# A change to a kernel

A Trainium2 kernel in raw Bass for eight cores. Each change is traced through the code before it is run; then its result is given, and at the end why.

## The inputs

From the reference program:

~~~python
D_MODEL = 1024
BATCH = 1
SEQ = 512
DEPTH = 2
CHUNK = 64
EPS = 1e-6
N_A_LAYERS = DEPTH // 2
N_B_LAYERS = DEPTH - N_A_LAYERS
SSM_EXPAND = 2
D_INNER = SSM_EXPAND * D_MODEL
SSM_HEAD_DIM = 64
N_SSM_HEADS = D_INNER // SSM_HEAD_DIM
N_SSM_GROUPS = 8
HEADS_PER_GROUP = N_SSM_HEADS // N_SSM_GROUPS
D_STATE = 128
SSM_CONV = 4
D_CONV_CH = D_INNER + 2 * N_SSM_GROUPS * D_STATE
D_IN_PROJ = D_INNER + D_CONV_CH + N_SSM_HEADS
ATT_HEAD_DIM = 64
N_Q_HEADS = D_MODEL // ATT_HEAD_DIM
N_KV_HEADS = 4
Q_PER_KV = N_Q_HEADS // N_KV_HEADS
Q_DIM = N_Q_HEADS * ATT_HEAD_DIM
KV_DIM = N_KV_HEADS * ATT_HEAD_DIM
WINDOW = 128
WINDOW_CHUNKS = WINDOW // CHUNK
D_FF = 2816
FFN_CONV = 3
kernel_name = "yoco_mamba2_swa_sink_convffn"
~~~

## The kernel

This version passes the check below. Parts that the changes do not touch are left out, as marked.

~~~python
from contextlib import ExitStack
import numpy as np
import concourse.bass as bass
from concourse import mybir
from concourse.alu_op_type import AluOpType as ALU
F32, F32R = mybir.dt.float32, mybir.dt.float32r
ACT = mybir.ActivationFunctionType
AX_X = mybir.AxisListType.X
EXP_SET = "natural_log_exp_and_others"
P = 128
CORES = 8
DM, SEQ, EPS = 1024, 512, 1e-6
KT = DM // P
# ... lines 14 to 17 left out
FT = DFF // P
CH = 64
# ... lines 20 to 23 left out
OUT = CH
NQ = OUT + 2
PAD = P - NQ
NV = 3 * CH
NU = NV + 2
HALO = 4
NC_ = NU + HALO
W0, WC0, V0, Q0T = SEQ - NU, SEQ - NC_, SEQ - NV, SEQ - NQ
L2 = 3 * SC - W0
CS0 = 2 * SC - 1
NCS, CW = SEQ - CS0, W0 - CS0
OUT_K = DI // P
GROUP_SLABS = 6
N_IN = NG * GROUP_SLABS
OUT0 = N_IN
# ... lines 39 to 57 stand in the diff
    if _n == MORE0:
        _order = [RING + i for i in range(MORE)] + _order
    _place = _order.pop(0)
    _held = [m for m in range(_n) if PLACES[m][0] == _place]
    PLACES.append((_place, _held[-1] if _held else None, len(_held) + 1))
    _order.append(_place)
_cols, _n = {}, 0
for _name, _count in (("a_pre", KT), ("a_conv", 4 * 32), ("a_convb", 32), ("a_gate", OUT_K), ("a_post", KT),
                      ("kvn", KT), ("b_kv", 4), ("b_pre", KT), ("b_q", KT), ("b_o", KT), ("b_post", KT),
                      ("f_pre", 2 * KT), ("f_conv", 2 * 3 * 2 * FT), ("f_convb", 2 * 2 * FT), ("f_post", 2 * KT)):
# ... lines 68 to 76 left out
class Steps:
# ... lines 78 to 84 left out
    def link(self, ins):
        self.done(ins)
        self.wait()
# ... lines 88 to 90 left out
def col(k, name, i):
    return k.par[:, COL[name] + i:COL[name] + i + 1]
def sp_program(k, sp):
    def slab(n):
        place, before, _ = PLACES[n]
        if before is not None and split_order(before) is not None:
            sp.wait_ge(*k.lo_ready(before))
        elif before is not None:
            sp.wait_ge(k.slab_used, before + 1)
        elif n == MORE0:
            sp.wait_ge(k.slab_used, N_IN)
        sp.dma_start(k.raw[place], k.d_slabs[n * P:(n + 1) * P, :]).then_inc(k.raw_loaded[place], 16)
# ... lines 103 to 108 left out
    slab(0)
    x_tiles(1, 2)
    slab(1)
    x_tiles(3, 4)
    slab(2)
# ... lines 114 to 120 left out
    for n in range(3, U0):
        slab(n)
# ... lines 123 to 125 left out
    sp.dma_start(k.rows[:, :], k.d_rows.to_broadcast([OUT, DM])).then_inc(k.late_loaded, 16)
    for n in range(U0, N_SLABS):
        slab(n)
# ... lines 129 to 133 left out
def pool_program(k, pool):
    pool.memset(k.ones[:, :], 1.0).then_inc(k.ones_set, 1)
    pool.wait_ge(k.ones_set, 1)
    pool.affine_select(out=k.ident[:, :], in_=k.ones[:, :], compare_op=ALU.is_equal, fill=0.0,
# ... lines 138 to 147 left out
    pool.wait_ge(k.slab_used, U0)
    pool.memset(k.o2[:, :, NQ:P], 0.0).then_inc(k.padded, 1)
    pool.memset(k.hs1[:, :, NQ:P], 0.0).then_inc(k.padded, 1)
    add_squares(0, NU)
    add_squares(1, NV)
# ... lines 153 to 156 left out
def pe_program(k, pe):
    ps = k.ps
# ... lines 159 to 161 left out
    def full(n, c, bank):
        wh, wl = parts(n, c)
        pe.matmul(ps[:, bank, :], wh, k.hs[:, c, 0, :], start=(c == 0), stop=False)
        pe.matmul(ps[:, bank, :], wh, k.hs[:, c, 1, :], start=False, stop=False)
        return pe.matmul(ps[:, bank, :], wl, k.hs[:, c, 0, :], start=False, stop=(c == KT - 1))
    def window(n, c, bank):
# ... lines 168 to 170 left out
        return pe.matmul(ps[:, bank, 0:src.shape[1]], weights(n, c), src, start=(c == 0), stop=(c == KT - 1))
    def slab_ready(n):
        if split_order(n) is not None:
            pe.wait_ge(*k.lo_ready(n))
        else:
            place, _, held = PLACES[n]
            pe.wait_ge(k.raw_loaded[place], 16 * held)
    def weights(n, c, w=P):
        return k.raw[PLACES[n][0]][:, c * w:(c + 1) * w]
    def slab(n, bank, block):
        slab_ready(n)
        for c in range(KT):
            last = block(n, c, bank)
        last.then_inc(k.slab_used, 1)
    def first_slabs(jobs, parts_done, base, also=None, skew=0, lead=0):
        for step in range(KT + lead + skew * (len(jobs) - 1)):
            if step < KT:
                pe.wait_ge(parts_done, base + step + 1)
            if also:
                also(step)
            for j, (n, bank, block) in enumerate(jobs):
                c = step - lead - skew * j
                if not 0 <= c < KT:
                    continue
                if c == 0:
                    slab_ready(n)
                last = block(n, c, bank)
                if c == KT - 1:
                    last.then_inc(k.slab_used, 1)
    pe.wait_ge(k.ones_set, 1)
    pe.wait_ge(k.consts_ready, 2)
    def keep_clock(n, bank=7, at=0):
        for _ in range(n):
            last = pe.matmul(ps[:, bank, at:at + P], k.ones[:, :], k.ones[:, :], start=True, stop=True)
        return last
    def ssd_1(g):
# ... lines 207 to 213 left out
        for j in range(2):
            for c in range(4):
                t = slice(c * SC, (c + 1) * SC)
                last = pe.transpose(ps[:, 5 + j, t], k.xt[p][:, j, t], k.ident[:, :])
            last.then_inc(k.xtok_ready, 1)
        pe.wait_ge(k.xbc_done, g * 4 + 3)
        for c in range(3):
            t = slice(c * SC, (c + 1) * SC)
            last = pe.transpose(ps[:, 7, t], k.bt[p][:, t], k.ident[:, :])
# ... lines 223 to 244 left out
    def ssd_4(g):
        pe.wait_ge(k.state_done, g + 1)
        for j, bank in enumerate((7, 4)):
            for c, t in enumerate((slice(0, L2), slice(L2, NU))):
                last = pe.matmul(ps[:, bank, t], k.hst[:, c, j * P:(j + 1) * P], k.ct[g % 2][:, t], start=True, stop=True)
# ... lines 250 to 253 left out
    def token_columns():
        pe.wait_ge(k.dtw_done, 1)
        for c in range(4):
            for i, src in enumerate((k.dt_, k.cs, k.dtw)):
                last = pe.transpose(ps[:, 4, c * 96 + i * NH:c * 96 + (i + 1) * NH], src[:, c * SC:(c + 1) * SC], k.ident[0:NH, 0:NH])
        last.then_inc(k.tok_ready, 1)
    def in_proj_group(G):
        g = G - 1
        for j in range(GROUP_SLABS if G < NG else 2):
            n = G * GROUP_SLABS - 2 + j
            if n < GROUP_SLABS:
                slab(n, FIRST_BANKS[n], window)
# ... lines 266 to 274 left out
            slab(n, j % 3, window if j in (0, 1, 5) else full)
# ... lines 276 to 287 left out
    def with_first_slabs(step):
        if step < KT:
            w = slice(step * NH, (step + 1) * NH)
            if step == 0:
                pe.wait_ge(k.wdt_lo_done, 1)
            pe.matmul(ps[0:NH, 3, :], k.wdt_hi[:, w], k.hs[:, step, 0, :], start=(step == 0), stop=False)
            pe.matmul(ps[0:NH, 3, :], k.wdt_hi[:, w], k.hs[:, step, 1, :], start=False, stop=False)
            last = pe.matmul(ps[0:NH, 3, :], k.wdt_lo[:, w], k.hs[:, step, 0, :], start=False, stop=(step == KT - 1))
        if step == KT - 1:
            last.then_inc(k.dt_ready, 1)
        if step == SUM_STEP:
            pe.wait_ge(k.sq_added, KT)
            pe.matmul(ps[:, 6, :], k.ones[:, :], k.acc[:, :], start=True, stop=True).then_inc(k.sums_ready, 1)
    keep_clock(WARM[0])
    first_slabs([(j, FIRST_BANKS[j], full) for j in range(3)], k.lo_part_done, 0, with_first_slabs, 2, 1)
    slab(3, FIRST_BANKS[3], window)
    for G in range(1, NG + 1):
        in_proj_group(G)
    def out_part(kk, *ms):
        for m in ms:
            last = pe.matmul(ps[:, m, 0:NU], weights(OUT0 + kk, m), k.yn[:, kk, :], start=(kk == 0), stop=False)
        return last
    def slab_rows(n, src, width, start=False, order=range(KT), free={}):
        slab_ready(n)
        for m in order:
            if m in free:
                pe.wait_ge(k.u_done, free[m])
            last = pe.matmul(ps[:, m, 0:width], weights(n, m), src, start=start, stop=False)
        last.then_inc(k.slab_used, 1)
    def tail_rows(n, srcs, width):
        for j in range(2):
            slab_ready(n + j)
        for m in range(KT):
            for j in range(2):
                last = pe.matmul(ps[:, m, 0:width], weights(n + j, m), srcs[j], start=False, stop=(j == 1))
                if m == KT - 1 and j == 0:
                    last.then_inc(k.slab_used, 1)
            last.then_inc(k.mix_ready if m < KT - 1 else k.slab_used, 1)
    pe.wait_ge(k.xbc_scaled, 4 * NG)
    for kk in range(EARLY):
        slab_ready(OUT0 + kk)
        pe.wait_ge(k.yn_done, kk + 1)
        out_part(kk, 2)
    keep_clock(WARM[3], 4)
# ... lines 332 to 346 left out
    for kk in range(EARLY):
        out_part(kk, 3).then_inc(k.slab_used, 1)
# ... lines 349 to 358 left out
    def pre_squares(t, width):
        pe.wait_ge(k.bsq_added, t * (KT - 1) + KT - 1)
        pe.matmul(ps[:, 7, 0:width], k.ones[:, :], k.stream_sums[:, 0:width], start=True, stop=True).then_inc(k.sq_summed, 1)
    post_squares(0, NU)
    keep_clock(WARM[1], 7, 256).then_inc(k.warmed, 1)
    up = lambda n, c, bank: pe.matmul(ps[:, bank, 0:NU], weights(n, c), k.hs0[:, c, :], start=(c == 0), stop=(c == KT - 1))
    first_slabs([(U0 + j, j, up) for j in range(4)], k.part_done, 0, lambda step: step == KT and pre_squares(0, NU), 1)
    for p in range(2, FT):
        if p >= 3:
            pe.wait_ge(k.u_done, p - 2)
        for v in range(2):
            slab(U0 + 2 * p + v, 2 * (p % 3) + v, up)
    last_up = [2 * (p % 3) + v for p in range(FT - 3, FT) for v in range(2)]
    for kk in range(FT - 2):
        pe.wait_ge(k.f_prod_done, kk + 1)
        if kk == 0:
            slab_rows(D0, k.f0[:, 0, :], NV, True, (6, 7, *last_up), {last_up[2 * i]: FT - 2 + i for i in range(3)})
        else:
            slab_rows(D0 + kk, k.f0[:, kk, :], NV)
    pe.wait_ge(k.f_prod_done, FT)
    tail_rows(D0 + FT - 2, [k.f0[:, FT - 2 + j, :] for j in range(2)], NV)
# ... lines 380 to 428 stand in the diff
        for t in range(4):
            c = slice(t * NQ, (t + 1) * NQ)
            pe.transpose(ps[:, a, c], k.probs[u][:, t, 0:P], k.ident[0:NQ, 0:NQ])
            last = pe.transpose(ps[0:CH, b, c], k.probs[u][:, t, P:NV], k.ident[0:NQ, 0:NQ])
        last.then_inc(k.pt_ready, 1)
    def mix_values(u):
        kt, h = u // 2, u % 2
        pe.wait_ge(k.pta_done, u + 1)
        pe.wait_ge(k.ptb_done[kt], h + 1)
# ... lines 438 to 453 stand in the diff
                                 start=(j == 0), stop=(j == 3))
                if m == KT - 1:
# ... lines 456 to 472 stand in the diff
            last = pe.matmul(ps[:, bank, 0:NQ], k.ones[:, :], k.sqs[:, c, 0:NQ], start=(c == 0), stop=(c == KT - 1))
        if half:
            last.then_inc(k.sq1_summed, 1)
    sum_squares(k.osq_done, 0, 7)
    keep_clock(WARM[2], 2)
    sum_squares(k.osq_done, 1, 7)
    keep_clock(WARM[2], 2)
    for ct in range(CT1):
        if ct >= 3:
            pe.wait_ge(k.u1_done, ct - 2)
        for i in range(4):
            n = U1 + 4 * ct + i
            slab_ready(n)
            for c in range(KT):
                if n == U1 and c % 4 == 0:
                    pe.wait_ge(k.hs1_done, c // 4 + 1)
                last = pe.matmul(ps[:, ct % 3, i * P:(i + 1) * P], weights(n, c), k.hs1[:, c, :], start=(c == 0), stop=(c == KT - 1))
            last.then_inc(k.slab_used, 1)
# ... lines 491 to 493 left out
    def down_pair(p, ct):
        for e in range(2):
            last = pe.matmul(ps[OUT * e:OUT * e + OUT, 4 + ct, :], k.f1[:, 2 * p + e, :], weights(D1 + 2 * p + e, ct, 512),
                             start=(p == 0), stop=(p == FT // 2 - 1))
            if ct:
                last.then_inc(k.slab_used, 1)
        return last
    def pair_ready(p):
        pe.wait_ge(k.f1_prod_done, p + 1)
        slab_ready(D1 + 2 * p)
        slab_ready(D1 + 2 * p + 1)
    for p in range((FT - LATE) // 2):
        if p == 2:
            for c in range(KT):
                last = pe.transpose(ps[0:OUT, 6 + c // 4, (c % 4) * P:(c % 4 + 1) * P], k.h1[:, c, 2:NQ], k.ident[:, :])
# ... lines 509 to 519 left out
def act_program(k, act):
    ps = k.ps
    own = Steps(act, k.act_own)
    def high(G, j):
        n, i = G * GROUP_SLABS + j, 3 * G + j
        if i >= HALVES:
            act.wait_ge(k.slab_used, (i - HALVES) // 3 * GROUP_SLABS + (i - HALVES) % 3 + 1)
        place, _, held = PLACES[n]
        act.wait_ge(k.raw_loaded[place], 16 * held)
        act.activation(k.whi[i % HALVES][:, :], k.raw[place], ACT.Copy).then_inc(k.hi_act, 1)
    def rsqrt(out, src, scale=1.0 / DM):
        n = src.shape[0]
        own.link(act.activation(out, src, ACT.Ln, bias=k.eps[0:n, :], scale=scale))
        return act.activation(out, out, ACT.Exp, scale=-0.5)
# ... lines 534 to 536 left out
    for c in range(KT):
        act.wait_ge(k.x_loaded[c], 16)
        act.activation(k.hs[:, c, 0, :], k.h[:, c, :], ACT.Copy, scale=col(k, "a_pre", c)).then_inc(k.hi_part_done, 1)
        if c == 0:
            act.wait_ge(k.wdt_loaded, 16)
            act.activation(k.wdt_hi[:, :], k.wdt[:, :], ACT.Copy).then_inc(k.wdt_hi_done, 1)
# ... lines 543 to 551 left out
    rsqrt(k.rpre[:, :], ps[:, 6, :]).then_inc(k.rstd_done, 1)
    def softplus_steps():
# ... lines 554 to 556 left out
        own.link(act.activation(k.dtx[:, :], k.dta[:, :], ACT.Identity, bias=k.hpar[:, 0:1]))
        own.link(act.activation(k.dta[:, :], k.dtx[:, :], ACT.Abs))
        act.activation(k.dte[:, :], k.dta[:, :], ACT.Exp, scale=-1.0).then_inc(k.dt_exp, 1)
# ... lines 560 to 562 left out
        own.link(act.activation(k.dtl[:, :], k.dtu[:, :], ACT.Ln))
        act.activation(k.dtr[:, :], k.dtl[:, :], ACT.Exp, scale=-1.0).then_inc(k.dt_exp, 1)
    def decay_sums():
        act.wait_ge(k.cs_done, 4)
        act.dma_start(k.d_cs, k.cs[:, :]).then_inc(k.cs_stored, 16)
        for c in range(4):
            t = slice(c * SC, (c + 1) * SC)
            act.activation(k.dtw[:, t], k.cs[:, t], ACT.Exp, scale=-1.0, bias=k.cs[:, (c + 1) * SC - 1:(c + 1) * SC]).then_inc(k.dt_exp, 1)
    def load_cs(g):
        if g >= 2:
            act.wait_ge(k.ydiag_ready, g - 1)
        rows = k.d_cs[g * HG:(g + 1) * HG, CS0:SEQ].rearrange("(o h) t -> o h t", o=1)
        act.dma_start(k.csb[g % 2][:, :, :], rows.to_broadcast([P, HG, NCS])).then_inc(k.cs_loaded[g % 2], 16)
    def tap0(G, i):
# ... lines 577 to 581 left out
        act.activation(dst, src, ACT.Identity, bias=col(k, "a_convb", tile), scale=col(k, "a_conv", 3 * 32 + tile)).then_inc(k.tap0_done, 1)
# ... lines 583 to 598 left out
    def decays(g):
# ... lines 600 to 602 left out
        for hh in range(HG):
            h = g * HG + hh
            for c, t in ((2, slice(CW, CW + L2)), (3, slice(CW + L2, NCS))):
                own.done(act.activation(k.csb[g % 2][:, hh, t], k.csb[g % 2][:, hh, t], ACT.Relu,
                                        bias=k.tok[:, c * 96 + NH + h:c * 96 + NH + h + 1], scale=-1.0))
        for j in range(2):
            act.wait_ge(k.act_own, own.n - (0 if j else HG))
            m = k.csb[g % 2][:, 2 * j:2 * j + 2, CW:NCS]
            act.activation(m, m, ACT.Exp, scale=-1.0).then_inc(k.l_done, 1)
    def b_tokens(g):
# ... lines 613 to 615 left out
        act.activation(k.btok[:, :, :], ps[:, 7, 0:3 * SC].rearrange("p (c n) -> p c n", c=3), ACT.Copy).then_inc(k.btok_done, 1)
    def gate_copy(g):
# ... lines 618 to 620 left out
        act.activation(k.grstd[:, :], ps[:, 3, 0:NU], ACT.Copy).then_inc(k.gate_copied, 1)
    def gate_rstd(g):
        act.wait_ge(k.gate_copied, g + 1)
        rsqrt(k.grstd[:, :], k.grstd[:, :], scale=1.0 / (DI // NG)).then_inc(k.gate_rstd_done, 1)
# ... lines 625 to 687 left out
    def mix_squares(t, end, width):
        for m in range(KT):
            if m < KT - 1:
                act.wait_ge(k.mix_ready, (KT - 1) * t + m + 1)
            else:
                act.wait_ge(k.slab_used, end)
            act.activation(k.sqs[:, m, 0:width], ps[:, m, 0:width], ACT.Square).then_inc(k.bsq_done, 1)
        act.wait_ge(k.sq_summed, 2 * t + 1)
        rsqrt(k.rpost[:, 0:width], ps[:, 0, 256:256 + width]).then_inc(k.rstd_done, 1)
    def next_parts(t, name, off, dst, h0, width):
# ... lines 698 to 703 stand in the diff
    mix_squares(0, U0, NU)
    next_parts(0, "f_pre", 0, k.hs0, W0, NU)
    for p in range(FT):
        q = p % 2
        act.wait_ge(k.u_done, p + 1)
        if p >= 2:
            act.wait_ge(k.f_prod_done, p - 1)
        for v in range(2):
            tile = p + v * FT
            act.activation(k.cv[q][:, v, :], k.u[q][:, v, 2:NU], ACT.Identity, bias=col(k, "f_convb", tile),
                           scale=col(k, "f_conv", 2 * 2 * FT + tile)).then_inc(k.ftap0_done, 1)
        act.wait_ge(k.fconv_done, 2 * p + 1)
        act.activation(k.cv[q][:, 0, :], k.cv[q][:, 0, :], ACT.Silu).then_inc(k.fsilu_done, 1)
# ... lines 717 to 731 stand in the diff
            act.activation(k.probs[u][:, i, :], k.probs[u][:, i, :], ACT.Exp, bias=k.nmax[u][:, i:i + 1],
                           scale=CH ** -0.5, accum_out=k.psum_[u][:, i:i + 1])
        act.activation(k.esink[u][:, :], k.dsink[u][:, :], ACT.Exp).then_inc(k.exp_done, 1)
    def probs_by_keys(u):
        act.wait_ge(k.pt_ready, u + 1)
        if u < 2:
            act.activation(k.ptb[u][:, :, :].rearrange("p i q -> p (i q)"), ps[0:CH, VALUE_BANKS[u][1], 0:4 * NQ], ACT.Copy).then_inc(k.ptb_done[0], 1)
        if u >= 2:
            act.wait_ge(k.o_ready, u - 1)
# ... lines 741 to 749 stand in the diff
    exp_scores(2)
    exp_scores(3)
    probs_by_keys(2)
    probs_by_keys(3)
    o_copy(1)
    for half in range(2):
        act.wait_ge(k.mixt_done, half + 1)
        act.activation(k.sqs[:, 4 * half:4 * half + 4, 0:NQ], k.mixt[:, 4 * half:4 * half + 4, :], ACT.Square).then_inc(k.osq_done, 1)
    act.wait_ge(k.sq1_summed, 1)
# ... lines 759 to 764 left out
    for ct in range(CT1):
# ... lines 766 to 769 left out
        for i in range(4):
            tile = 2 * ct + i % 2 + (i // 2) * FT
            last = act.activation(k.cv1[q][:, i, :], k.u1[q][:, i, 2:NQ], ACT.Identity,
                                  bias=col(k, "f_convb", 2 * FT + tile), scale=col(k, "f_conv", (3 + 2) * 2 * FT + tile))
# ... lines 774 to 777 left out
    def low_half(half):
        if half == 0:
            act.wait_ge(k.down_ready, 1)
        else:
            act.wait_ge(k.slab_used, N_SLABS)
        act.activation(k.lowd[:, half, :], ps[OUT:2 * OUT, 4 + half, :], ACT.Copy).then_inc(k.lowd_done, 1)
# ... lines 784 to 792 left out
def dve_program(k, dve):
    ps = k.ps
    own = Steps(dve, k.dve_own)
    dve.memset(k.eps[:, :], EPS).then_inc(k.eps_set, 1)
    dve.wait_ge(k.scales_loaded, 16)
    for c in range(KT):
        dve.wait_ge(k.hi_part_done, c + 1)
        dve.scalar_tensor_tensor(out=k.hs[:, c, 1, :], in0=k.h[:, c, :], scalar=col(k, "a_pre", c), in1=k.hs[:, c, 0, :],
                                 op0=ALU.mult, op1=ALU.subtract).then_inc(k.lo_part_done, 1)
# ... lines 802 to 813 left out
    for c in range(KT):
        dve.wait_ge(k.x_loaded[c], 16)
        dve.tensor_scalar(k.hw[:, c, :], k.h[:, c, WC0:SEQ], col(k, "a_pre", c), None, ALU.mult).then_inc(k.window_done, 1)
    dve.wait_ge(k.par_loaded, 16)
    dve.wait_ge(k.rstd_done, 1)
    def scale_xbc(G, i):
        dve.wait_ge(k.slab_used, G * GROUP_SLABS + i + 1)
# ... lines 821 to 823 left out
        bank = (2, 0, 1, 2)[i] if G else FIRST_BANKS[i]
        if i == 3:
            if G:
                dve.wait_ge(k.z_scaled, G * 2)
            dve.tensor_tensor(k.xbc[1][:, 0:NC_], ps[:, bank, 0:NC_], k.rpre[:, WC0:SEQ], ALU.mult).then_inc(k.xbc_scaled, 1)
        else:
            dve.tensor_tensor(k.xbc[i % 2][:, :], ps[:, bank, :], k.rpre[:, :], ALU.mult).then_inc(k.xbc_scaled, 1)
    def conv(G, i):
# ... lines 832 to 835 left out
        for s in (1, 2, 3):
            src, dst = (u[:, HALO - s:NC_ - s], acc[:, 0:NU]) if i == 3 else (u[:, 0:SEQ - s], acc[:, s:SEQ])
            ins = dve.scalar_tensor_tensor(out=dst, in0=src, scalar=col(k, "a_conv", (3 - s) * 32 + tile), in1=dst,
                                           op0=ALU.mult, op1=ALU.add)
            if s < 3:
                own.link(ins)
            else:
                ins.then_inc(k.conv_done, 1)
    def scale_z(g, j):
        dve.wait_ge(k.slab_used, g * GROUP_SLABS + GROUP_SLABS - 1 + j)
        if g:
            dve.wait_ge(k.y_done, g * 2)
        bank = j if g else FIRST_BANKS[4 + j]
        dve.tensor_tensor(k.sz[:, j, :], ps[:, bank, 0:NU], k.rpre[:, W0:SEQ], ALU.mult).then_inc(k.z_scaled, 1)
# ... lines 850 to 852 left out
    def dt_steps():
        dve.wait_ge(k.dt_ready, 1)
        dve.tensor_tensor(k.dta[:, :], ps[0:NH, 3, :], k.rpre[0:NH, :], ALU.mult).then_inc(k.dt_scaled, 1)
# ... lines 856 to 861 left out
        own.link(dve.tensor_scalar(k.dta[:, :], k.dtu[:, :], -1.0, None, ALU.add))
        own.link(dve.tensor_tensor(k.dte[:, :], k.dte[:, :], k.dta[:, :], ALU.subtract))
    def decay_steps():
        dve.wait_ge(k.dt_exp, 3)
        own.link(dve.tensor_tensor(k.dte[:, :], k.dte[:, :], k.dtr[:, :], ALU.mult))
        own.link(dve.tensor_tensor(k.dte[:, :], k.dte[:, :], k.dtl[:, :], ALU.add))
        own.link(dve.scalar_tensor_tensor(out=k.dt_[:, :], in0=k.dtx[:, :], scalar=0.0, in1=k.dte[:, :], op0=ALU.max, op1=ALU.add))
        own.link(dve.tensor_tensor(k.dt_[:, :], k.dt_[:, :], k.dtmask[:, :], ALU.mult))
        own.link(dve.tensor_scalar(k.dta[:, :], k.dt_[:, :], k.aneg[:, :], -1.0, ALU.mult, ALU.mult))
        for c in range(4):
            t = slice(c * SC, (c + 1) * SC)
            dve.tensor_tensor_scan(out=k.cs[:, t], data0=k.ones[0:NH, :], data1=k.dta[:, t], initial=0.0,
                                   op0=ALU.mult, op1=ALU.add).then_inc(k.cs_done, 1)
    def dt_columns():
        dve.wait_ge(k.dt_exp, 7)
        dve.wait_ge(k.cs_done, 4)
        dve.tensor_tensor(k.dtw[:, :], k.dtw[:, :], k.dt_[:, :], ALU.mult).then_inc(k.dtw_done, 1)
# ... lines 879 to 883 left out
    def ssd_1(g):
# ... lines 885 to 887 left out
        dve.tensor_tensor(k.cbm[:, 0:L2], ps[:, 3, 0:L2], k.tri[:, SC - L2:SC], ALU.mult)
        dve.tensor_tensor(k.cbm[:, L2:NU], ps[:, 3, L2:NU], k.tri[:, :], ALU.mult).then_inc(k.cbm_done, 1)
    def x_tokens(g):
        if g:
            dve.wait_ge(k.ydiag_ready, g)
        for j in range(2):
            dve.wait_ge(k.xtok_ready, g * 2 + j + 1)
            for dst, i, c0, n in ((k.xdt, 0, 2, 2), (k.xdd, 2, 0, 3)):
                h0 = g * HG + 2 * j
                w = tokv[:, c0:c0 + n, i, h0:h0 + 2].rearrange("p c (h o) -> p c h o", o=1)
                dve.tensor_tensor(dst[:, :, j * P:(j + 1) * P].rearrange("p c (h d) -> p c h d", h=2),
                                  ps[:, 5 + j, c0 * SC:(c0 + n) * SC].rearrange("p (c h d) -> p c h d", c=n, h=2),
                                  w.to_broadcast([P, n, 2, 64]), ALU.mult).then_inc(k.xtok_done, 1)
    def ssd_2(g):
        dve.wait_ge(k.cbm_done, g + 1)
        for j in range(2):
            dve.wait_ge(k.l_done, g * 2 + j + 1)
            m = k.csb[g % 2][:, 2 * j:2 * j + 2, CW:NCS]
            dve.tensor_tensor(m, m, mid(k.cbm[:, :], 2), ALU.mult).then_inc(k.m_done, 1)
    def ssd_3(g):
# ... lines 908 to 911 left out
        for c in (1, 2):
            w = k.dec[g % 2][:, :, c - 1:c].to_broadcast([P, HG, 64])
            before = ps[:, 4, 0:256] if c == 1 else k.hst[:, 0, :]
            own.link(dve.tensor_tensor(k.htmp[:, :].rearrange("p (h d) -> p h d", h=HG),
                                       before.rearrange("p (h d) -> p h d", h=HG), w, ALU.mult))
            added = ps[:, 4, 256:512] if c == 1 else ps[:, 3, 0:256]
            ins = dve.tensor_tensor(k.hst[:, c - 1, :], k.htmp[:, :], added, ALU.add)
            if c == 1:
                own.link(ins)
            else:
                ins.then_inc(k.state_done, 1)
    def ssd_4(g):
        dve.wait_ge(k.ydiag_ready, g + 1)
        for j in range(2):
            tile = g * 2 + j
            own.link(dve.scalar_tensor_tensor(out=k.yt[j][:, :], in0=k.xt[g % 2][:, j, W0:SEQ], scalar=k.dskip[:, tile:tile + 1],
                                              in1=ps[:, 5 + j, 0:NU], op0=ALU.mult, op1=ALU.add))
            if j == 0:
                dve.wait_ge(k.yoff_ready, g + 1)
            own.link(dve.tensor_tensor(k.yo, ps[:, (7, 4)[j], 0:NU], k.e2[g % 2][:, j, :], ALU.mult))
            own.link(dve.tensor_tensor(k.yt[j][:, :], k.yt[j][:, :], k.yo, ALU.add))
            if j == 0:
                dve.wait_ge(k.z_done, g * 2 + 2)
            dve.tensor_tensor(k.yg[:, tile % 4, :], k.yt[j][:, :], k.sz[:, j, :], ALU.mult).then_inc(k.y_done, 1)
# ... lines 936 to 938 left out
    def norm_y(g):
        dve.wait_ge(k.gate_rstd_done, g + 1)
        for tile in (2 * g, 2 * g + 1):
            dve.scalar_tensor_tensor(out=k.yn[:, tile, :], in0=k.yg[:, tile % 4, :], scalar=col(k, "a_gate", tile),
                                     in1=k.grstd[:, :], op0=ALU.mult, op1=ALU.mult).then_inc(k.yn_done, 1)
# ... lines 944 to 996 left out
    def boundary(t, w_post, off, h0, width):
        dve.wait_ge(k.rstd_done, 2 + 2 * t)
        def scaled(c):
            if c == KT - 1:
                dve.wait_ge(k.warmed, t + 1)
            own.done(dve.scalar_tensor_tensor(out=k.mix[:, c, 0:width], in0=ps[:, c, 0:width], scalar=col(k, w_post, off + c),
                                              in1=k.rpost[:, 0:width], op0=ALU.mult, op1=ALU.mult))
        scaled(0)
        for c in range(KT):
            own.wait()
            dve.tensor_tensor(k.h[:, c, h0:SEQ], k.h[:, c, h0:SEQ], k.mix[:, c, 0:width], ALU.add).then_inc(k.h_done, 1)
# ... lines 1008 to 1011 left out
    def f_product(p):
# ... lines 1013 to 1015 left out
        dve.tensor_tensor(k.f0[:, p, :], k.cv[q][:, 0, :], k.cv[q][:, 1, :], ALU.mult).then_inc(k.f_prod_done, 1)
    for p in range(FT):
        q, b = p % 2, 2 * (p % 3)
        dve.wait_ge(k.slab_used, U0 + 2 * p + 2)
        dve.tensor_tensor(k.u[q][:, :, :], ps[:, b:b + 2, 0:NU], mid(k.rpre[:, 0:NU], 2), ALU.mult).then_inc(k.u_done, 1)
# ... lines 1021 to 1023 left out
        for s in (1, 2):
            for v in range(2):
# ... lines 1026 to 1029 left out
                w = col(k, "f_conv", (2 - s) * 2 * FT + p + v * FT)
                ins = dve.scalar_tensor_tensor(out=k.cv[q][:, v, :], in0=k.u[q][:, v, 2 - s:NU - s], scalar=w, in1=k.cv[q][:, v, :],
                                               op0=ALU.mult, op1=ALU.add)
                if s == 1:
                    own.done(ins)
                else:
                    ins.then_inc(k.fconv_done, 1)
    f_product(FT - 1)
    dve.wait_ge(k.late_loaded, 16 * 4)
    own.link(dve.tensor_scalar(k.nsink[:, :], k.nsink[:, :], -1.0, None, ALU.mult))
# ... lines 1040 to 1055 stand in the diff
            r = slice(64 * h, 64 * h + 64)
            dve.tensor_tensor(k.qz[r, 4 * kt:4 * kt + 4, h, :], k.qs[r, :, :], b[r, :, :].to_broadcast([64, 4, NQ]), ALU.add).then_inc(k.qz_done, 1)
    def masked_max(u):
        dve.wait_ge(k.scores_ready, u + 1)
        kt, h = u // 2, u % 2
        for i, bank in enumerate(SCORE_BANKS[u]):
            own.done(dve.tensor_tensor(k.probs[u][:, 2 * i:2 * i + 2, :], ps[0:NQ, bank, 0:2 * NV].rearrange("p (i t) -> p i t", i=2),
                                       mid(k.amask[:, :], 2), ALU.add))
        own.wait()
        dve.tensor_reduce(out=k.rmax[u][:, :], in_=k.probs[u][:, :, :], axis=AX_X, op=ALU.max).then_inc(k.masked, 1)
        dve.wait_ge(k.masked, u + 1)
        sink = k.nsink[:, kt * 8 + h * 4:kt * 8 + h * 4 + 4]
        own.link(dve.scalar_tensor_tensor(out=k.nmax[u][:, :], in0=k.rmax[u][:, :], scalar=-(CH ** -0.5), in1=sink, op0=ALU.mult, op1=ALU.min))
        dve.tensor_tensor(k.dsink[u][:, :], k.nmax[u][:, :], sink, ALU.subtract).then_inc(k.nmax_done, 1)
    def normalise(u):
        dve.wait_ge(k.exp_done, u + 1)
        own.link(dve.tensor_tensor(k.den[u][:, :], k.psum_[u][:, :], k.esink[u][:, :], ALU.add))
        own.link(dve.reciprocal(k.den[u][:, :], k.den[u][:, :]))
        w = k.den[u][:, :].rearrange("p (i o) -> p i o", o=1).to_broadcast([NQ, 4, NV])
        dve.tensor_tensor(k.probs[u][:, :, :], k.probs[u][:, :, :], w, ALU.mult).then_inc(k.probs_done, 1)
    def probs_by_keys(u):
        dve.wait_ge(k.pt_ready, u + 1)
        dve.wait_ge(k.o_ready, u - 1)
        dve.tensor_copy(k.ptb[u % 2][:, :, :].rearrange("p i q -> p (i q)"), ps[0:CH, VALUE_BANKS[u % 2][1], 0:4 * NQ]).then_inc(k.ptb_done[1], 1)
    def by_tile(name, off, half):
# ... lines 1081 to 1092 stand in the diff
    normalise(3)
    probs_by_keys(2)
    probs_by_keys(3)
    halves = [slice(0, 4), slice(4, 8)]
    def o_half(kt, half):
        return ps[:, HALF_BANKS[kt][half], :].rearrange("p (i q) -> p i q", i=4)[:, :, 0:NQ]
    dve.wait_ge(k.slab_used, O0 + 4)
    for half, t in enumerate(halves):
        own.done(dve.tensor_tensor(k.mixa[:, t, :], o_half(0, half), by_tile("b_o", 0, half), ALU.add))
    own.wait()
    for half, t in enumerate(halves):
        if half == 0:
            dve.wait_ge(k.half_ready, 1)
        else:
            dve.wait_ge(k.slab_used, U1)
        dve.tensor_tensor(k.mixt[:, t, :], o_half(1, half), k.mixa[:, t, :], ALU.add).then_inc(k.mixt_done, 1)
    for half, t in enumerate(halves):
        dve.wait_ge(k.mixt_done, half + 1)
        own.done(dve.tensor_tensor(k.mixw[:, t, :], k.mixt[:, t, :], by_tile("b_post", 0, half), ALU.mult))
    dve.wait_ge(k.rcol_done, 1)
    own.wait()
    def weigh(t):
        own.done(dve.tensor_tensor(k.mixw[:, t, :], k.mixw[:, t, :], mid(k.rpost1[:, :], 4), ALU.mult))
    weigh(halves[0])
    for half, t in enumerate(halves):
        own.wait()
        dve.tensor_tensor(k.h1[:, t, :], k.mixw[:, t, :], k.h[:, t, Q0T:SEQ], ALU.add).then_inc(k.h1_done, 1)
# ... lines 1120 to 1122 left out
        dve.tensor_tensor(k.hs1[:, t, 0:NQ], k.h1[:, t, :], by_tile("f_pre", KT, half), ALU.mult).then_inc(k.hs1_done, 1)
    dve.wait_ge(k.rcol_done, 2)
    own.link(dve.tensor_tensor(k.rpre1[:, :], k.rpre1[:, :], k.colmask[:, :], ALU.mult))
    def f1_product(ct):
# ... lines 1127 to 1129 left out
        dve.tensor_tensor(k.f1[:, 2 * ct:2 * ct + 2, :], k.cv1[q][:, 0:2, :], k.cv1[q][:, 2:4, :], ALU.mult).then_inc(k.f1_prod_done, 1)
    for ct in range(CT1):
        q = ct % 2
        dve.wait_ge(k.slab_used, U1 + 4 * ct + 4)
        dve.tensor_tensor(k.u1[q][:, :, :], ps[:, ct % 3, :].rearrange("p (i q) -> p i q", i=4)[:, :, 0:NQ],
                          mid(k.rpre1[:, :], 4), ALU.mult).then_inc(k.u1_done, 1)
# ... lines 1136 to 1139 left out
        for s in (1, 2):
            if s == 2:
                own.wait()
            for i in range(4):
                tile = 2 * ct + i % 2 + (i // 2) * FT
                ins = dve.scalar_tensor_tensor(out=k.cv1[q][:, i, :], in0=k.u1[q][:, i, 2 - s:NQ - s],
                                               scalar=col(k, "f_conv", (3 + 2 - s) * 2 * FT + tile), in1=k.cv1[q][:, i, :],
                                               op0=ALU.mult, op1=ALU.add)
# ... lines 1148 to 1151 left out
    for half in range(2):
# ... lines 1153 to 1155 left out
        own.done(dve.tensor_tensor(k.outw[:, half, :], k.down[:, half, :], k.rows[:, half * 512:(half + 1) * 512], ALU.mult))
# ... lines 1157 to 1161 left out
    for half in range(2):
        dve.scalar_tensor_tensor(out=k.down[:, half, :], in0=k.outw[:, half, :], scalar=k.rcol[:, 0:1], in1=ps[0:OUT, 6 + half, :],
                                 op0=ALU.mult, op1=ALU.add).then_inc(k.final_done, 1)
def trunk(nc, d_x, d_slabs, d_wdt, d_par, d_hpar, d_dskip, d_sinks, d_rows, d_dtmask, d_amask, d_colmask, d_out):
# ... lines 1166 to 1169 left out
    k.d_cs = nc.dram_tensor("cs_scratch", (NH, SEQ), F32, kind="Internal").ap()
    with ExitStack() as ctx:
# ... lines 1172 to 1175 left out
        k.h = sb(ctx, "h", [P, KT, SEQ])
        k.raw = [sb(ctx, f"raw{s}", [P, DM])[:, :] for s in range(RING)]
        k.par = sb(ctx, "par", [P, N_COLS])
        k.ones, k.ident, k.tri = (sb(ctx, x, [P, P]) for x in ("ones", "ident", "tri"))
        k.eps = sb(ctx, "eps", [P, 1])
        k.rpre = sb(ctx, "rpre", [P, SEQ])
        k.sq = two(ctx, "sq", [P, SEQ])
        k.stream_sums = k.sq[0]
        with ExitStack() as st:
            with ExitStack() as s2:
                k.whi = [sb(s2, f"whi{s}", [P, DM], F32R) for s in range(HALVES)]
                k.wlo = [sb(s2, f"wlo{s}", [P, DM], F32R) for s in range(HALVES)]
                k.hs = sb(s2, "hs", [P, KT, 2, SEQ], F32R)
                k.xt, k.bt, k.ct = two(s2, "xt", [P, 2, SEQ]), two(s2, "bt", [P, SEQ]), two(s2, "ct", [P, NU])
                k.cacc, k.xbc = two(s2, "cacc", [P, SEQ]), two(s2, "xbc", [P, SEQ])
# ... lines 1191 to 1204 left out
                with ExitStack() as s3:
                    k.wdt = sb(s3, "wdt", [P, KT * NH])
                    k.wdt_hi, k.wdt_lo = (sb(s3, x, [P, KT * NH], F32R) for x in ("wdt_hi", "wdt_lo"))
                    k.acc = sb(s3, "acc", [P, SEQ])
                    k.dtx, k.dta, k.dte, k.dtu, k.dt_, k.dtr, k.cs, k.dtmask = (
                        sb(s3, x, [NH, SEQ]) for x in ("dtx", "dta", "dte", "dtu", "dt_", "dtr", "cs", "dtmask"))
# ... lines 1211 to 1213 left out
            k.rows = sb(st, "rows", [OUT, DM])
            k.nsink, k.amask, k.colmask = sb(st, "nsink", [NQ, 16]), sb(st, "amask", [NQ, NV]), sb(st, "colmask", [P, NQ])
            k.rpost = sb(st, "rpost", [P, NU])
            k.raw += [sb(st, f"more{i}", [P, DM])[:, :] for i in range(MORE)]
            k.sqs, k.mix = sb(st, "sqs", [P, KT, NU]), sb(st, "mix", [P, KT, NU])
            k.qz = sb(st, "qz", [P, KT, 2, NQ])
            k.o2, k.hs1 = sb(st, "o2", [P, KT, P]), sb(st, "hs1", [P, KT, P])
            k.mixa, k.mixt, k.mixw = (sb(st, x, [P, KT, NQ]) for x in ("mixa", "mixt", "mixw"))
            with ExitStack() as s2:
                k.hs0 = sb(s2, "hs0", [P, KT, NU])
                k.f0 = sb(s2, "f0", [P, FT, NV])
                k.u, k.cv = two(s2, "u", [P, 2, NU]), two(s2, "cv", [P, 2, NV])
            with ExitStack() as s2:
                k.hk, k.hq = sb(s2, "hk", [P, KT, NV]), sb(s2, "hq", [P, KT, P])
                k.kvs = two(s2, "kvs", [P, NV])
                k.kp, k.vp = sb(s2, "kp", [P, 2, NV]), sb(s2, "vp", [P, 2, NV])
                k.vtok = sb(s2, "vtok", [P, 4, P])
                k.qs = sb(s2, "qs", [P, 4, NQ])
                k.probs = [sb(s2, f"probs{u}", [NQ, 4, NV]) for u in range(4)]
                k.rmax, k.nmax, k.dsink, k.esink, k.psum_, k.den = (
                    [sb(s2, f"{x}{u}", [NQ, 4]) for u in range(4)] for x in ("rmax", "nmax", "dsink", "esink", "psum", "den"))
                k.pta, k.ptb = two(s2, "pta", [P, 4, NQ]), two(s2, "ptb", [CH, 4, NQ])
# ... lines 1236 to 1243 left out
        k.ps = ctx.enter_context(nc.psum_tensor("ps", [P, 8, 512], F32))
        def sems(*names):
            return [ctx.enter_context(nc.semaphore(name)) for name in names]
        k.wdt_loaded, k.par_loaded, k.small_loaded, k.late_loaded, k.stored, k.ones_set, k.consts_ready, k.eps_set = sems(
            "wdt_loaded", "par_loaded", "small_loaded", "late_loaded", "stored", "ones_set", "consts_ready", "eps_set")
        k.hi_act, k.scales_loaded, k.lo_dve, k.window_done, k.slab_used, k.act_own, k.dve_own = sems(
            "hi_act", "scales_loaded", "lo_dve", "window_done", "slab_used", "act_own", "dve_own")
# ... lines 1251 to 1266 left out
        k.mix_ready, k.bsq_done, k.bsq_added, k.sq_summed, k.h_done, k.part_done, k.warmed, k.padded = sems(
            "mix_ready", "bsq_done", "bsq_added", "sq_summed", "h_done", "part_done", "warmed", "padded")
        k.u_done, k.ftap0_done, k.fconv_done, k.fsilu_done, k.f_prod_done = sems(
            "u_done", "ftap0_done", "fconv_done", "fsilu_done", "f_prod_done")
        k.hq_done, k.kv_scaled, k.kv_done, k.vtok_ready, k.vtok_done, k.qz_zeroed, k.qz_done = sems(
            "hq_done", "kv_scaled", "kv_done", "vtok_ready", "vtok_done", "qz_zeroed", "qz_done")
        k.scores_ready, k.masked, k.nmax_done, k.exp_done, k.probs_done, k.pt_ready, k.pta_done = sems(
            "scores_ready", "masked", "nmax_done", "exp_done", "probs_done", "pt_ready", "pta_done")
        k.o_ready, k.o_done, k.half_ready, k.mixt_done, k.osq_done, k.sq1_summed, k.rcol_done = sems(
            "o_ready", "o_done", "half_ready", "mixt_done", "osq_done", "sq1_summed", "rcol_done")
# ... lines 1277 to 1300 left out
def kernel(**inputs):
# ... lines 1302 to 1304 left out
    def tiles(v):
        return v.reshape(-1, P).T
    def slabs_a(w):
        return w.reshape(KT, P, -1, P).transpose(2, 1, 0, 3).reshape(-1, P, DM)
    w_in = a["a_in_proj"][0]
    w_in_tiles = slabs_a(w_in[:, :N_IN * P])
    xbc = DI // P
    order = [t for g in range(NG) for t in (xbc + 2 * g, xbc + 2 * g + 1, xbc + 16 + g, xbc + 24 + g, 2 * g, 2 * g + 1)]
    def by_kv(v, axis):
        v = np.moveaxis(v, axis, 0)
# ... lines 1315 to 1324 stand in the diff
        "a_pre": a["a_norm_pre"], "a_conv": a["a_conv_w"], "a_convb": a["a_conv_b"], "a_gate": a["a_gate_norm"],
        "a_post": a["a_norm_post"], "kvn": a["kv_norm"], "b_kv": a["b_kv"], "b_pre": a["b_norm_pre"],
        "b_q": by_kv(a["b_q"][0], 0), "b_o": a["b_o"], "b_post": a["b_norm_post"], "f_pre": a["f_norm_pre"],
        "f_conv": a["f_conv_w"], "f_convb": a["f_conv_b"], "f_post": a["f_norm_post"],
    }
    arrays = {
        "slabs": slabs.reshape(N_SLABS * P, DM),
        "wdt": w_in[:, N_IN * P:].reshape(KT, P, NH).transpose(1, 0, 2).reshape(P, KT * NH),
        "par": np.concatenate([tiles(params[n]) for n in COL], axis=1),
        "hpar": np.stack([a["a_dt_bias"][0], a["a_a_log"][0]], axis=1),
        "dskip": a["a_d_skip"][0].reshape(OUT_K, 2).T,
        "sinks": a["sinks"][0].reshape(1, 16),
        "rows": a["f_norm_post"][1].reshape(1, DM),
    }
    arrays = {n: np.ascontiguousarray(v) for n, v in arrays.items()}
    padded = np.concatenate([np.zeros((SEQ - OUT, DM), np.float32), a["x"][0]])
    maps, shapes = [], {}
    for core in range(CORES):
        first = (core + 1) * OUT - SEQ
        within = np.arange(SEQ) + first >= 0
        key_chunk, key = np.arange(NV) // CH, within[V0:]
        query_chunk = np.where(np.arange(NQ) < 2, 1, 2)
        seen = (key_chunk <= query_chunk[:, None]) & (key_chunk >= query_chunk[:, None] - 1) & key
        own = {
            "x": padded[core * OUT:core * OUT + SEQ].T.reshape(KT, P, SEQ).transpose(1, 0, 2),
            "dtmask": np.broadcast_to(within.astype(np.float32), (NH, SEQ)),
# ... lines 1351 to 1353 left out
        own = {n: np.ascontiguousarray(v) for n, v in own.items()} | arrays
# ... lines 1355 to 1358 left out
    out = nc.dram_tensor("out", (OUT, DM), F32, kind="ExternalOutput").ap()
    trunk(nc, *(args[n] for n in ("x", "slabs", "wdt", "par", "hpar", "dskip", "sinks", "rows", "dtmask", "amask", "colmask")), out)
    r = run_bass_kernel_spmd(nc, maps, core_ids=list(range(CORES)))
    return np.concatenate([np.asarray(x["out"]) for x in r.results])[None]
~~~

## The check

Each version is built for the chip and then run in the instruction-level simulator with its race detector on. The run must end, and the outputs must be finite and agree with the reference within bounds. A version can fail by a data race, a semaphore race, a deadlock, NaN or inf, wrong values, a read of memory that it has not written, or a refusal by the build. The simulator fills memory that was never written with NaN and refuses most reads of bytes that still belong to an earlier tile.

## Change 1, to the kernel above

~~~diff
--- before.py
+++ after.py
@@ -39,19 +39,22 @@
 U0 = OUT0 + OUT_K
 D0 = U0 + 2 * FT
 KV0 = D0 + FT
-QS0 = KV0 + 4
-O0 = QS0 + KT
+QS0 = KV0 + 2
+VS0 = QS0 + KT
+O0 = VS0 + 2
 U1 = O0 + KT
 D1 = U1 + 2 * FT
 N_SLABS = D1 + FT
 CT1 = 2 * DFF // 512
 SUM_STEP = 10
 FIRST_BANKS = (2, 0, 1, 7, 4, 5)
-WARM = (9, 10, 4, 8, 6)
+WARM = (9, 10, 4, 8, 2)
 LATE = 4
-SCORE_BANKS = ((7, 0), (1, 2), (4, 5), (7, 0))
-HALF_BANKS = ((5, 0), (4, 6))
-VALUE_BANKS = ((6, 1), (3, 2))
+Q_ORDER = (0, 4, 1, 2, 3, 5, 6, 7)
+SCORE_BANKS = ((7, 0), (1, 4), (7, 0), (1, 4))
+HALF_BANKS = ((7, 4), (5, 6))
+VALUE_BANKS = ((5, 6), (2, 3))
+MIX_BANKS = (0, 1)
 MORE0 = OUT0 + RING
 PLACES, _order = [], list(range(RING))
 for _n in range(N_SLABS):
@@ -380,49 +383,43 @@
     post_squares(1, NV)
     keep_clock(WARM[1], 7, 256).then_inc(k.warmed, 1)
     kv = lambda n, c, bank: pe.matmul(ps[:, bank, 0:NV], weights(n, c), k.hk[:, c, :], start=(c == 0), stop=(c == KT - 1))
-    first_slabs([(KV0 + j, j, kv) for j in range(4)], k.part_done, KT, lambda step: step == KT and pre_squares(1, NV), 1)
-    def query_slab(t):
-        slab_ready(QS0 + t)
-        for c in range(KT):
-            if t == 0:
-                pe.wait_ge(k.hq_done, c + 1)
-            last = pe.matmul(ps[:, 5 + t // 4, (t % 4) * P:(t % 4 + 1) * P], weights(QS0 + t, c), k.hq[:, c, :],
-                             start=(c == 0), stop=(c == KT - 1))
-        last.then_inc(k.slab_used, 1)
+    def query(n, c, bank):
+        t = Q_ORDER[n - QS0]
+        if n < QS0 + 2:
+            pe.wait_ge(k.hq_done, c + 1)
+        return pe.matmul(ps[:, 2 + t // 4, (t % 4) * P:(t % 4 + 1) * P], weights(n, c), k.hq[:, c, :],
+                         start=(c == 0), stop=(c == KT - 1))
+    first_slabs([(KV0, 0, kv), (KV0 + 1, 1, kv), (QS0, 2, query), (QS0 + 1, 3, query)], k.part_done, KT,
+                lambda step: step == KT and pre_squares(1, NV), 1)
     def scores(u):
         kt, h = u // 2, u % 2
         pe.wait_ge(k.qz_done, u + 1)
         pe.wait_ge(k.kv_done, kt + 1)
         if u == 1:
-            pe.wait_ge(k.kv_scaled, 3)
-        if u == 2:
+            pe.wait_ge(k.kv_scaled, 2)
+        if u >= 2:
+            pe.wait_ge(k.masked, u - 1)
+        if u == 3:
             pe.wait_ge(k.vtok_done, 1)
-        if u == 3:
-            pe.wait_ge(k.masked, 1)
         for t in range(4):
             last = pe.matmul(ps[0:NQ, SCORE_BANKS[u][t // 2], (t % 2) * NV:(t % 2 + 1) * NV], k.qz[:, kt * 4 + t, h, :], k.kp[:, kt, :],
                              start=True, stop=True)
         last.then_inc(k.scores_ready, 1)
-    for t in range(KT):
-        query_slab(t)
-        if t == 2:
-            pe.wait_ge(k.kv_done, 4)
-            for kt in range(2):
-                pe.transpose(ps[:, 4, kt * P:(kt + 1) * P], k.vp[:, kt, 0:P], k.ident[:, :])
-                last = pe.transpose(ps[0:CH, 4, (2 + kt) * P:(3 + kt) * P], k.vp[:, kt, P:NV], k.ident[:, :])
-            last.then_inc(k.vtok_ready, 1)
-        if t == 5:
-            scores(0)
-            scores(1)
-    scores(2)
-    scores(3)
+    def v_tokens():
+        pe.wait_ge(k.masked, 2)
+        pe.wait_ge(k.kv_done, 4)
+        for kt in range(2):
+            pe.transpose(ps[:, 4, kt * P:(kt + 1) * P], k.vp[:, kt, 0:P], k.ident[:, :])
+            last = pe.transpose(ps[0:CH, 4, (2 + kt) * P:(3 + kt) * P], k.vp[:, kt, P:NV], k.ident[:, :])
+        last.then_inc(k.vtok_ready, 1)
     def values(u):
         kt, h = u // 2, u % 2
         a, b = VALUE_BANKS[u % 2]
         pe.wait_ge(k.probs_done, u + 1)
         if u == 0:
+            pe.wait_ge(k.kv_scaled, 4)
+        if u == 1:
             pe.wait_ge(k.qz_done, 4)
-            pe.wait_ge(k.masked, 2)
         if u >= 2:
             pe.wait_ge(k.pta_done, u - 1)
             pe.wait_ge(k.ptb_done[0], u - 1)
@@ -438,16 +435,17 @@
         if h == 0:
             pe.wait_ge(k.masked, 3 + kt)
         r = slice(64 * h, 64 * h + 64)
-        pe.matmul(ps[r, (4, 7)[kt], 0:4 * NQ], k.vtok[:, kt, r], k.pta[u % 2][:, :, :], start=True, stop=False)
-        pe.matmul(ps[r, (4, 7)[kt], 0:4 * NQ], k.vtok[0:CH, 2 + kt, r], k.ptb[u % 2][:, :, :], start=False, stop=True).then_inc(k.o_ready, 1)
-    def o_columns(kt):
+        pe.matmul(ps[r, MIX_BANKS[kt], 0:4 * NQ], k.vtok[:, kt, r], k.pta[u % 2][:, :, :], start=True, stop=False)
+        pe.matmul(ps[r, MIX_BANKS[kt], 0:4 * NQ], k.vtok[0:CH, 2 + kt, r], k.ptb[u % 2][:, :, :], start=False, stop=True).then_inc(k.o_ready, 1)
+    def o_ready(kt):
         pe.wait_ge(k.o_done, kt + 1)
         if kt == 0:
             pe.wait_ge(k.masked, 4)
             pe.wait_ge(k.padded, 2)
         for j in range(4):
             slab_ready(O0 + 4 * kt + j)
-        for m in range(KT):
+    def o_columns(kt, *ms):
+        for m in ms:
             for j in range(4):
                 kk = 4 * kt + j
                 last = pe.matmul(ps[:, HALF_BANKS[kt][m // 4], (m % 4) * P:(m % 4 + 1) * P], weights(O0 + kk, m), k.o2[:, kk, :],
@@ -456,17 +454,32 @@
                     last.then_inc(k.slab_used, 1)
             if kt and m == 3:
                 last.then_inc(k.half_ready, 1)
+    for i in range(2, 6):
+        slab(QS0 + i, 2, query)
+    scores(0)
+    scores(1)
+    for i in range(6, KT):
+        slab(QS0 + i, 3, query)
+    for i in range(2):
+        slab(VS0 + i, 5 + i, kv)
+    scores(2)
+    v_tokens()
     values(0)
     values(1)
+    scores(3)
     mix_values(0)
     mix_values(1)
-    keep_clock(WARM[4], 6)
-    o_columns(0)
+    keep_clock(WARM[4], 3)
+    o_ready(0)
+    o_columns(0, 0, 1, 2, 3, 4, 5)
     values(2)
     values(3)
+    o_columns(0, 6)
     mix_values(2)
     mix_values(3)
-    o_columns(1)
+    o_columns(0, 7)
+    o_ready(1)
+    o_columns(1, *range(KT))
     def sum_squares(done, half, bank):
         pe.wait_ge(done, half + 1)
         for c in range(4 * half, 4 * half + 4):
@@ -698,6 +711,8 @@
         for c in range(KT):
             act.wait_ge(k.h_done, KT * t + c + 1)
             act.activation(dst[:, c, :], k.h[:, c, h0:SEQ], ACT.Copy, scale=col(k, name, off + c)).then_inc(k.part_done, 1)
+            if t:
+                act.activation(k.hq[:, c, :], k.h[:, c, SEQ - P:SEQ], ACT.Copy, scale=col(k, "b_pre", c)).then_inc(k.hq_done, 1)
             act.activation(k.sqs[:, c, 0:width], k.h[:, c, h0:SEQ], ACT.Square).then_inc(k.bsq_done, 1)
         act.wait_ge(k.sq_summed, 2 * t + 2)
         rsqrt(k.rpre[:, 0:width], ps[:, 7, 0:width]).then_inc(k.rstd_done, 1)
@@ -717,15 +732,14 @@
     act.preload_act_table_set(EXP_SET)
     mix_squares(1, KV0, NV)
     next_parts(1, "kvn", 0, k.hk, V0, NV)
-    for c in range(KT):
-        act.activation(k.hq[:, c, :], k.h[:, c, SEQ - P:SEQ], ACT.Copy, scale=col(k, "b_pre", c)).then_inc(k.hq_done, 1)
-    for i in range(4):
+    def kv_bias(i):
         act.wait_ge(k.kv_scaled, i + 1)
         dst = (k.kp if i < 2 else k.vp)[:, i % 2, :]
         act.activation(dst, k.kvs[i % 2][:, :], ACT.Identity, bias=col(k, "b_kv", i)).then_inc(k.kv_done, 1)
-    act.wait_ge(k.vtok_ready, 1)
-    act.activation(k.vtok[:, 0:2, :], ps[:, 4, 0:2 * P].rearrange("p (k d) -> p k d", k=2), ACT.Copy)
-    act.activation(k.vtok[0:CH, 2:4, :], ps[0:CH, 4, 2 * P:4 * P].rearrange("p (k d) -> p k d", k=2), ACT.Copy).then_inc(k.vtok_done, 1)
+    def v_tokens():
+        act.wait_ge(k.vtok_ready, 1)
+        act.activation(k.vtok[:, 0:2, :], ps[:, 4, 0:2 * P].rearrange("p (k d) -> p k d", k=2), ACT.Copy)
+        act.activation(k.vtok[0:CH, 2:4, :], ps[0:CH, 4, 2 * P:4 * P].rearrange("p (k d) -> p k d", k=2), ACT.Copy).then_inc(k.vtok_done, 1)
     def exp_scores(u):
         act.wait_ge(k.nmax_done, u + 1)
         for i in range(4):
@@ -741,9 +755,14 @@
         act.activation(k.pta[u % 2][:, :, :].rearrange("p i q -> p (i q)"), ps[:, VALUE_BANKS[u % 2][0], 0:4 * NQ], ACT.Copy).then_inc(k.pta_done, 1)
     def o_copy(kt):
         act.wait_ge(k.o_ready, 2 * kt + 2)
-        act.activation(k.o2[:, kt * 4:kt * 4 + 4, 0:NQ], ps[:, (4, 7)[kt], 0:4 * NQ].rearrange("p (i q) -> p i q", i=4), ACT.Copy).then_inc(k.o_done, 1)
+        act.activation(k.o2[:, kt * 4:kt * 4 + 4, 0:NQ], ps[:, MIX_BANKS[kt], 0:4 * NQ].rearrange("p (i q) -> p i q", i=4), ACT.Copy).then_inc(k.o_done, 1)
+    kv_bias(0)
+    kv_bias(1)
     exp_scores(0)
     exp_scores(1)
+    kv_bias(2)
+    kv_bias(3)
+    v_tokens()
     probs_by_keys(0)
     probs_by_keys(1)
     o_copy(0)
@@ -1040,16 +1059,18 @@
     dve.memset(k.qz[:, :, :, :], 0.0).then_inc(k.qz_zeroed, 1)
     boundary(1, "f_post", 0, V0, NV)
     dve.wait_ge(k.rstd_done, 5)
-    for i in range(4):
-        dve.wait_ge(k.slab_used, KV0 + i + 1)
-        if i >= 2:
+    def kv_scale(i):
+        if i < 2:
+            dve.wait_ge(k.slab_used, KV0 + i + 1)
+        else:
+            dve.wait_ge(k.slab_used, VS0 + i - 1)
             dve.wait_ge(k.kv_done, i - 1)
-        dve.tensor_tensor(k.kvs[i % 2][:, :], ps[:, i, 0:NV], k.rpre[:, 0:NV], ALU.mult).then_inc(k.kv_scaled, 1)
+        dve.tensor_tensor(k.kvs[i % 2][:, :], ps[:, (0, 1, 5, 6)[i], 0:NV], k.rpre[:, 0:NV], ALU.mult).then_inc(k.kv_scaled, 1)
     def queries(kt):
-        dve.wait_ge(k.slab_used, QS0 + 4 * kt + 4)
+        dve.wait_ge(k.slab_used, QS0 + (5, KT)[kt])
         if kt:
             dve.wait_ge(k.qz_done, 2)
-        own.link(dve.tensor_tensor(k.qs[:, :, :], ps[:, 5 + kt, :].rearrange("p (i q) -> p i q", i=4)[:, :, PAD:P],
+        own.link(dve.tensor_tensor(k.qs[:, :, :], ps[:, 2 + kt, :].rearrange("p (i q) -> p i q", i=4)[:, :, PAD:P],
                                    mid(k.rpre[:, NV - NQ:NV], 4), ALU.mult))
         b = k.par[:, COL["b_q"] + 4 * kt:COL["b_q"] + 4 * kt + 4].rearrange("p (i o) -> p i o", o=1)
         for h in range(2):
@@ -1081,12 +1102,16 @@
         i = COL[name] + off + 4 * half
         return k.par[:, i:i + 4].rearrange("p (i o) -> p i o", o=1).to_broadcast([P, 4, NQ])
     dve.wait_ge(k.qz_zeroed, 1)
+    kv_scale(0)
+    kv_scale(1)
     queries(0)
     masked_max(0)
     masked_max(1)
     queries(1)
     normalise(0)
+    kv_scale(2)
     normalise(1)
+    kv_scale(3)
     masked_max(2)
     masked_max(3)
     normalise(2)
@@ -1315,10 +1340,11 @@
         v = v.reshape(2, 2, 4, CH, *v.shape[1:]).swapaxes(1, 2).reshape(v.shape)
         return np.moveaxis(v, 0, axis)
     up1 = a["f_up"][1].reshape(DM, 2, CT1, 2 * P).transpose(0, 2, 1, 3).reshape(DM, -1)
+    kv_slabs = slabs_a(a["w_kv"])
     slabs = np.concatenate([
         w_in_tiles[order], a["a_out_proj"][0].reshape(-1, P, DM),
         slabs_a(a["f_up"][0]).reshape(2, FT, P, DM).swapaxes(0, 1).reshape(-1, P, DM), a["f_down"][0].reshape(-1, P, DM),
-        slabs_a(a["w_kv"]), slabs_a(by_kv(a["w_q"][0], 1)), by_kv(a["w_o"][0], 0).reshape(-1, P, DM),
+        kv_slabs[:2], slabs_a(by_kv(a["w_q"][0], 1))[list(Q_ORDER)], kv_slabs[2:], by_kv(a["w_o"][0], 0).reshape(-1, P, DM),
         slabs_a(up1), a["f_down"][1].reshape(-1, P, DM),
     ])
     params = {
~~~

### Trace

1. The diff, in order.
   - Constants: four KV slabs become two K slabs at `KV0`, eight query slabs at `QS0 = KV0 + 2`, two V slabs at `VS0`, then `O0`. `Q_ORDER`, `MIX_BANKS` and the score, half and value banks are set anew; `WARM[4]` goes from 6 to 2.
   - PE: `first_slabs` takes K0, K1 and two query slabs. The waits in `scores` and `values` change, `v_tokens` becomes a function, `mix_values` uses banks 0 and 1, `o_columns` takes a column list, and the tail order is new.
   - ACT: the `hq` copies move into `next_parts`; `kv_bias` is split around the first exps.
   - DVE: `kv_scale` is split, its banks are (0,1,5,6), and queries read banks 2 and 3.
   - Host: slabs are reordered to match.

2. Slab numbering. Before, 4 + 8 = 12 slabs lay between `KV0` and `O0`; now 2 + 8 + 2 = 12. The host gives `kv_slabs[:2]`, queries in `Q_ORDER`, `kv_slabs[2:]`, so slab `QS0+i` holds tile `Q_ORDER[i]`, the `t` that `query` looks up. PE consumes K0, K1, QS0..QS0+7, VS0, VS0+1, O0.., which is ascending, so `slab_used` keeps its meaning for the SP ring.

3. First slabs. At step 0 K0 writes bank 0, at step 1 K1 bank 1, at step 2 tile 0 bank 2, at step 3 tile 4 bank 3. Is `boundary` still reading bank 3? Step 3 waits for four parts beyond the base, hence for the matching `h_done`; the bank 3 `mix` operation precedes that `h` add behind `own.wait()`. The two interleaved query groups sit in different banks, so neither `start` clears the other's bits; the Trainium skill (PSUM) says such a flag clears a whole bank on the written quadrants.

4. `hq` is now written early. Its bytes overlap `hs0` and `f0` of the closed scope. Can PE still read those? `mix_squares(1, KV0, NV)` on ACT waits for `slab_used` at `KV0`, after the last layer-0 down matmul. Each copy also follows `h_done`. PE reads `hq[:, c]` in the first two query slabs behind `hq_done >= c + 1`; by c = 7 all eight are covered, so later slabs need no wait. At step 8 `pre_squares` waits for squares that ACT makes after `hq`, with no dependence back on PE: no cycle.

5. Queries. Slabs QS0+2..QS0+5 are tiles 1, 2, 3, 5. `queries(0)` waits for `QS0 + 5`, meaning tiles 0, 4, 1, 2, 3, so bank 2 is whole. Tile 5, running meanwhile, writes bank 3. `queries(1)` waits for `QS0 + 8`, all of bank 3, and `qz_done >= 2` protects `qs`.

6. Scores 0 and 1. `scores(0)` writes banks 7 and 0. Bank 7 was read by ACT's `rsqrt`, whose linked Ln precedes `kv_bias(0)`; bank 0 was read by `kv_scale(0)`. `kv_done >= 1` covers both. `scores(1)` writes banks 1 and 4: `kv_scaled >= 2` covers bank 1, and bank 4's `boundary` read precedes `qz_done`. `kp[:, 0]` is written by then.

7. V slabs. They write banks 5 and 6, last read in `boundary`, finished before `qz_done`. `kv_scale(2)` waits for `VS0 + 1` and `kv_scale(3)` for `VS0 + 2`, with `kv_done` 1 and 2 before `kvs[0]` and `kvs[1]` are overwritten. The indices agree with the read banks (5, 6) and bias columns 2 and 3.

8. `scores(2)` returns to banks 7 and 0. It waits for `masked >= 1`, which the reduce posts only after both PSUM reads of `masked_max(0)` passed `own.wait()`. `kp[:, 1]` is ready at `kv_done >= 2`. PE's `v_tokens` writes bank 4 after `masked >= 2`, so `masked_max(1)` has left it; `kv_done >= 4` supplies `vp`.

9. Is there a cycle here? PE waits for `kv_done` 4. ACT reaches `kv_bias(2)` after exps 0 and 1, which need `nmax_done` 2. DVE gets that from `scores_ready` 2, then `queries(1)` needs slabs QS0+6 and QS0+7, issued right after `scores(1)`. `normalise(0)`, `kv_scale(2)`, `normalise(1)`, `kv_scale(3)` need only finished exps and V slabs issued before `scores(2)`. `scores(2)` needs `qz_done` 3, from `queries(1)`. Everything advances.

10. Values 0 and 1. `values(0)` writes banks 5 and 6 after `kv_scaled >= 4`; `values(1)` writes 2 and 3 after `qz_done >= 4`, past both `qs` reads. The removed `masked >= 2` in `values(0)` is not missed, since PE's `v_tokens` already took it.

11. `scores(3)` writes banks 1 and 4: `masked >= 2` clears bank 1 and `vtok_done >= 1` clears ACT's reading of bank 4. That wait also precedes `mix_values(0)`, which reads `vtok`; its first copy has no increment, but the second follows on ACT's strict FIFO queue and posts. `mix_values(0)` writes bank 0 after `masked >= 3`, so `masked_max(2)` has left it. Its halves use rows 0:64 and 64:128, separate quadrants.

12. `keep_clock(WARM[4], 3)` writes bank 3, which held `values(1)`. ACT's read there ends before `ptb_done[0] >= 2`, taken by `mix_values(1)`. That closes the warm-up.

13. Output columns. `o_ready(0)` takes `o_done` 1 and `masked` 4, freeing banks 7 and 4; columns 0..3 go to 7, columns 4..7 to 4. `values(2)` overwrites 5 and 6 after `pta_done` and `ptb_done[0]` reach 1; `values(3)` overwrites 2 and 3 at 2. `mix_values(2)` enters bank 1 after `masked >= 4`. ACT writes `pta[0]` for unit 2 behind `o_ready >= 1`; DVE writes `ptb[0]` likewise.

14. Does splitting column 7 off starve anyone? PE needs `probs_done`, and ACT and DVE need `pt_ready` and `o_ready`, none needing `slab_used` at `O0 + 4`; DVE waits for that only after `probs_by_keys(3)`, which uses `pt_ready` 4. PE posts the four increments at m = 7 before `o_ready(1)` asks for slabs O0+4..O0+7.

15. `o_columns(1)` writes banks 5 and 6. ACT's bank 5 read is closed by `pta_done >= 3`, DVE's bank 6 read by `ptb_done[1] >= 1`, both in `mix_values(2)`. DVE reads bank 5 after `half_ready` while PE fills 6, and bank 6 only after `slab_used` at `U1`.

16. Later users. `sum_squares` writes bank 7 after `osq_done`, which follows `mixt`, and DVE's `own.wait()` finished the bank 7 and 4 reads first. Bank 2 warm-up follows `pta_done >= 4`. Up slabs reuse 0 and 1 after `o_done` 1 and 2. Down banks 4 and 5, and transposes into 6 and 7, come after `hs1_done`, hence after both half reads. Some tail reads are left out, so their exact banks cannot be checked, though the tail's printed banks are untouched.

17. Weighing: no access stands unordered, no count is short, and no wait closes a cycle. The riskiest new access is `scores(3)` writing banks 1 and 4 soon after their reads; `masked >= 2` and `vtok_done >= 1` close it. The forecast is a pass, with the small remaining doubt in the omitted tail.

Verdict before the run: it passes the check (chance of passing: 90 in 100).

### Result

The version passed the check. It also gave the right result on a Trainium2 chip.

## Why change 1 passed

A near version failed with a data race:

~~~text
PsumBankConflict: PSUM bank conflict (core 0): DVE READ(ps) and the earlier PE WRITE(ps) both use PSUM bank 4, partitions 0-31, and nothing orders them: the earlier instruction is PE instruction #1886 and engine DVE is only synchronized with PE instructions through #1880.
Prior Instruction I-2852 :  PE Matmult out=[dt.float32@ps_set+2048:[[4096, 128], [1, 128]]] in=[dt.float32@ones_set:[[128, 128], [1, 128]], dt.float32@ones_set:[[128, 128], [1, 128]]] start_tensor_calc=True stop_tensor_calc=True tile_size=(128, 128) tile_position=(0, 0) 
[cut]
~~~

From that version to this one:

~~~diff
--- before.py
+++ after.py
@@ -470,5 +470,5 @@
     mix_values(0)
     mix_values(1)
-    keep_clock(WARM[4], 4)
+    keep_clock(WARM[4], 3)
     o_ready(0)
     o_columns(0, 0, 1, 2, 3, 4, 5)
~~~

The tightest place is the warm-up between `mix_values(1)` and `o_ready(0)`. `scores(3)` fills banks 1 and 4, and DVE's `masked_max(3)` reads them. At the warm-up PE has waited only for `masked` 3, in `mix_values(0)`. `masked` 4 is taken afterwards, in `o_ready(0)`. So bank 4 may still be under read.

`keep_clock(WARM[4], 3)` avoids it. Bank 3 was last read by ACT's `probs_by_keys(1)`. `mix_values(1)` waits for `ptb_done[0]` to reach 2, so that read is finished. DVE's earlier bank 3 read in `queries(1)` is closed by `qz_done >= 4` in `values(1)`.

The near version had `keep_clock(WARM[4], 4)`. The message shows a PE matmul of `ones` by `ones`, #1886, against a DVE read of bank 4, with DVE ordered with PE only through #1880. The message does not name the reader, but the code leaves only `masked_max(3)`: `masked` 2 closed the earlier score read of bank 4, and the next one waits for `slab_used` at `O0 + 4`, after the warm-up.

The deciding rule comes from the message and the Trainium skill's PSUM page: two engines may not use one bank and quadrant without an order, whatever the columns. In the kernel before the change the warm-up used bank 6, the first bank of `values(0)`, whose ACT read `pta_done` had closed, while `scores(3)` used banks 7 and 0.

The trace in hindsight. The forecast was right. Step 12 decided it: the warm-up in bank 3 follows ACT's read through `ptb_done[0] >= 2`. Step 17 instead named `scores(3)` as the riskiest access. That one is also closed, by `masked >= 2` and `vtok_done >= 1`, but the near version broke at the warm-up. Step 13 gives the fact that makes bank 4 unsafe there: `masked` 4 is first taken in `o_ready(0)`, after the warm-up. Step 16 rested partly on left-out tail lines. The simulator pass settles that doubt for the checker; the chip run shows a right result.

To carry over. When PSUM banks are reassigned, check each dummy clock-keeping matmul as a real write: the last reader of its bank must be closed by a wait that PE has taken before the dummy, not by one just after it.
